# A change to a kernel

A Trainium2 kernel in raw Bass. Each change is traced through the code before it is run; then its result is given, and at the end why.

## The inputs

From the reference program:

~~~python
D_MODEL = 1024
BATCH = 1
SEQ = 1024
DEPTH = 2
N_MIXERS = 2
EPS = 1e-6
ATTN_HEADS = 16
ATTN_KV_HEADS = 4
ATTN_HEAD_DIM = D_MODEL // ATTN_HEADS
ATTN_GROUP = ATTN_HEADS // ATTN_KV_HEADS
WINDOW = 128
BLOCK = 128
ROPE_THETA = 500000.0
ROPE_DIM = ATTN_HEAD_DIM // 4
Q_W = ATTN_HEADS * ATTN_HEAD_DIM
KV_W = ATTN_KV_HEADS * ATTN_HEAD_DIM
MEM_LEN = 256
MEM_HEADS = 4
MEM_HEAD_DIM = 128
MEM_W = MEM_HEADS * MEM_HEAD_DIM
LRU_WIDTH = D_MODEL
LRU_BLOCKS = 8
LRU_BLOCK_DIM = LRU_WIDTH // LRU_BLOCKS
LRU_C = 8.0
CONV_WIDTH = 4
CONV_LEFT = (CONV_WIDTH - 1) // 2
ATTN_IN_W = Q_W + 2 * KV_W + MEM_W
LRU_IN_W = 2 * LRU_WIDTH + MEM_W
MIX_OUT_W = Q_W + MEM_W
D_FF = 4 * D_MODEL
NEG = -1e30
DEPTH_2 = 1
HEAD_DIM = 64
SB_HEADS = 8
SW_HEADS = 8
SW_KV_HEADS = 2
SB_WIDTH = SB_HEADS * HEAD_DIM
SW_WIDTH = SW_HEADS * HEAD_DIM
SW_KV_WIDTH = SW_KV_HEADS * HEAD_DIM
MIX_WIDTH = SB_WIDTH + SW_WIDTH
RMS_EPS = 1e-6
NEG_INF = -1e30
_drawn_inputs = setup_inputs
def setup_inputs(seed=0):
    out = dict(first_inputs(seed))
    for name, value in second_inputs(seed + 1).items():
        if name != "x":
            out[name + "_2"] = value
    return out
def setup_inputs(seed=0):
    import zlib
    import numpy as np
    out = dict(_drawn_inputs(seed))
    spreads = {}
    factors = {'mem_norm': 8.0,
     'attn_sinks': 8.0,
     'lru_ba': 8.0,
     'lru_bx': 8.0,
     'b_ada_2': 8.0,
     'norm_g_2': 8.0,
     'sinks_2': 64.0,
     'final_g_2': 27.767}
    for name, (base, spread) in spreads.items():
        noise = np.random.default_rng([zlib.crc32(name.encode()), seed]).standard_normal(out[name].shape)
        drawn = base * np.exp(spread * noise) if base else spread * noise
        out[name] = __import__('jax').numpy.asarray(drawn.astype(out[name].dtype))
    for name, factor in factors.items():
        out[name] = (out[name] * factor).astype(out[name].dtype)
    return out
~~~

## The kernel

This version passes the check below. Parts that the changes do not touch are left out, as marked.

~~~python
from contextlib import ExitStack
import numpy as np
import concourse.bass as bass
from concourse import mybir
F32 = mybir.dt.float32
F32R = mybir.dt.float32r
BF16 = mybir.dt.bfloat16
I32 = mybir.dt.int32
ALU = mybir.AluOpType
ACT = mybir.ActivationFunctionType
AX = mybir.AxisListType
KB = 1024
VEC = {}
def _vec_layout():
    at = 0
    for name, n in (("mix_norm0", 8), ("mix_norm1", 8), ("mlp_norm0", 8), ("mlp_norm1", 8), ("mem_norm", 8),
                    ("final_norm", 8), ("norm_g_2", 8), ("final_g_2", 8), ("conv_w", 32), ("conv_b", 8),
                    ("ba", 16), ("bx", 16), ("lam", 16), ("c", 8), ("b_ada", 24), ("sinks", 16), ("sinks2", 8)):
# ... lines 19 to 53 left out
    def barrier(self, engines=("pe", "act", "dve", "pool")):
# ... lines 55 to 87 left out
def program(nc, D, out, stop=None, dbg=None):
    ctx = ExitStack()
    with ctx:
        def sb(name, shape, dt=F32):
            return ctx.enter_context(nc.sbuf_tensor(name, shape, dt))
        Q = Queues(nc, ctx)
        def sem(name):
            return ctx.enter_context(nc.semaphore(name))
# ... lines 96 to 103 left out
        def A(o, i, f, *a, **kw):
            return act(lambda e: e.activation(o, i, f, **kw), *a)
        def TT(o, x, y, op, *a):
            return dve(lambda e: e.tensor_tensor(o, x, y, op), *a)
        def STT(o, x, s, y, op0, op1, *a):
            return dve(lambda e: e.scalar_tensor_tensor(out=o, in0=x, scalar=s, in1=y, op0=op0, op1=op1), *a)
# ... lines 110 to 113 left out
        NR, NS, LA = 4, 3, 2
        raw = sb("raw", [128, NR, 1024])
        wsp = sb("wsp", [128, NS, 2, 1024], F32R)
        H = sb("H", [128, 2, 8, 1024], F32R)
# ... lines 118 to 121 left out
        modT = sb("modT", [128, 24])
        sm = sb("sm", [128, 160])
        perm, ident, ones, invf = cf[:, 0:128], cf[:, 128:256], cf[:, 256:384], cf[:, 384:385]
        identb, maskL, maskR, maskD, zerob = (cb[:, i * 128:(i + 1) * 128] for i in range(5))
        PS = ctx.enter_context(nc.psum_tensor("PS", [128, 8, 512], F32))
        free = [[] for _ in range(8)]
        names = [0]
        def place(off, shape, dt=F32):
            names[0] += 1
            with ExitStack() as st:
                if off:
                    st.enter_context(nc.sbuf_tensor(f"pad{names[0]}", [128, int(off) // 4], F32))
                return st.enter_context(nc.sbuf_tensor(f"p{names[0]}", shape, dt))
        def V(name, i=0, n=1):
            return vec[:, VEC[name] + i:VEC[name] + i + n]
        def fz(ap):
            return ap.bitcast(F32)
        order = []
        def blocks(name, idx, pieces=8):
            for i in idx:
                order.append((name, i, pieces))
        blocks("kv0", range(8))
        blocks("kv1", range(8))
        blocks("in0", range(16))
        blocks("out0", range(12))
# ... lines 147 to 155 stand in the diff
            blocks("up1", range(4 * g, 4 * g + 4))
            blocks("dn1", range(4 * g, 4 * g + 4))
        blocks("in2", range(26))
        blocks("out2", range(8))
        s_raw = [sem(f"s_raw{i}") for i in range(NR)]
        loads, splits, uses = {}, {}, {}
        def load(b):
            if b >= len(order) or b in loads:
                return
            name, i, n = order[b]
            loads[b] = Q.dma(s_raw[b % NR], raw[:, b % NR, 0:n * 128], D[name][i, :, :],
                             splits.get(b - NR))
        def split(b):
            if b >= len(order) or b in splits:
                return
            load(b)
            n = order[b][2] * 128
            src = raw[:, b % NR, 0:n]
            h, l = wsp[:, b % NS, 0, 0:n], wsp[:, b % NS, 1, 0:n]
            o1 = A(h, src, ACT.Copy, loads[b], uses.get(b - NS), splits.get(b - NS))
            if order[b][0] in ("in1", "lruw"):
                o2 = pool(lambda e: e.tensor_tensor(l, src, fz(h), ALU.subtract), o1, uses.get(b - NS), loads[b],
                          splits.get(b - NS))
            else:
                o2 = TT(l, src, fz(h), ALU.subtract, o1, uses.get(b - NS), loads[b], splits.get(b - NS))
# ... lines 181 to 213 left out
        c_cb = A(cb[:, :], cb_raw[:, :], ACT.Copy, cbl)
        c_tri = A(triR[:, :, :].rearrange("p a b -> p (a b)"), tri_raw[:, :], ACT.Copy, tril)
        eps_ = 1e-6
        X = place(0, [128, 8, 1024])
        def mm(o, l, r, start, stop, *a, **kw):
            return pe(lambda e: e.matmul(o, l, r, start=start, stop=stop, **kw), *a)
        pair = [0]
        def take_pair():
            p = pair[0]
            pair[0] = (p + 1) % 4
            return p
        def project(name, count, K, rhs, evac, N=1024, first=None):
            later = first
            for n in range(count):
                p = take_pair()
                ps = PS[:, 2 * p:2 * p + 2, :].rearrange("p a b -> p (a b)")
                wait = [free[2 * p], free[2 * p + 1]]
                for k in range(K):
                    wh, wl, ready = piece(name)
                    rh, rl, ops = rhs(k)
                    for i, (w, r) in enumerate(((wh, rh), (wh, rl), (wl, rh))):
                        for c in range(0, N, 512):
                            m = min(512, N - c)
                            op = mm(ps[:, c:c + m], w, r[:, c:c + m], k == 0 and i == 0, k == K - 1 and i == 2,
                                    ready, ops, *wait)
                        wait = []
                    piece_done(op)
                if later:
                    later()
                fr, later = evac(n, p, ps[:, 0:N], op)
                free[2 * p] = free[2 * p + 1] = fr
            if later:
                later()
            return op
        def project_rows(name, C, T, lhs, evac):
            per = 512 // (128 * C)
            nb = T // per
            if nb % 2 == 0:
                ps_ = [take_pair() for _ in range(nb // 2)]
                banks = [b for p in ps_ for b in (2 * p, 2 * p + 1)]
            for x in banks:
                if per > 1:
                    mm(PS[:, x, :], zerob, cb[:, 0:512], True, False, c_cb, free[x], skip_group_check=True)
            for k in range(8):
# ... lines 258 to 266 left out
                for t in range(T):
                    x = banks[t // per]
                    dst = PS[:, x, (t % per) * n:(t % per) * n + n]
                    for i, (l, wi) in enumerate(((hh, 0), (hh, 1), (hl, 0))):
                        op = mm(dst, l[:, t * 128:t * 128 + 128], w[:, wi, :], per == 1 and k == 0 and i == 0,
                                k == 7 and i == 2, ready, ops, free[x] if k == 0 and per == 1 else None,
                                skip_group_check=per > 1)
                piece_done(op)
            view = [PS[:, banks[t // per], (t % per) * C * 128:(t % per + 1) * C * 128] for t in range(T)]
            fr = evac(view, op)
            for x in banks:
                free[x] = fr
        Hops = [None] * 8
        def Hk(k):
            return H[:, 0, k, :], H[:, 1, k, :], Hops[k]
        def prepare(k, src, g, *after):
            hh, hl = H[:, 0, k, :], H[:, 1, k, :]
            a = A(hh, src, ACT.Copy, *after, c_vec, scale=g)
            d = STT(hl, src, g, fz(hh), ALU.mult, ALU.subtract, a, *after)
# ... lines 286 to 288 left out
        class Stats:
            def __init__(self, acc, sqs, start=None):
                self.acc, self.sqs, self.used, self.op, self.start = acc, sqs, [start, start], None, start
            def add(self, k, src, *after, scale=1.0, every=False):
                if k == 0:
                    self.op = A(self.acc, src, ACT.Square, *after, self.start, scale=scale)
                    return
                sq = self.sqs[k % 2]
                a = A(sq, src, ACT.Square, *after, self.used[k % 2], scale=scale)
                if k < 7 or every:
                    self.op = self.used[k % 2] = TT(self.acc, self.acc, sq, ALU.add, a, self.op)
                else:
                    self.op = [self.op, a]
            def total(self, N=1024, one=False):
                p = take_pair()
                ps = PS[:, 2 * p:2 * p + 2, :].rearrange("p a b -> p (a b)")[:, 0:N]
                for c in range(0, N, 512):
                    m = min(512, N - c)
                    o = mm(ps[:, c:c + m], ones, self.acc[:, c:c + m], True, one, self.op, c_cf, free[2 * p],
                           free[2 * p + 1])
                    if not one:
                        o = mm(ps[:, c:c + m], ones, self.sqs[1][:, c:c + m], False, True)
                return p, ps, o
        def rsqrt(R, y, t, M, *after):
            N = M.shape[1]
            ends = []
            for c in range(0, N, 512):
                cs = slice(c, min(N, c + 512))
                ends.append(A(t[:, cs], M[:, cs], ACT.Ln, *after))
            for i, c in enumerate(range(0, N, 512)):
                cs = slice(c, min(N, c + 512))
                ends[i] = A(y[:, cs], t[:, cs], ACT.Exp, ends[i], scale=-0.5)
            for i, c in enumerate(range(0, N, 512)):
                cs = slice(c, min(N, c + 512))
                o = TT(t[:, cs], y[:, cs], y[:, cs], ALU.mult, ends[i])
                o = TT(t[:, cs], t[:, cs], M[:, cs], ALU.mult, o)
                o = TS(t[:, cs], t[:, cs], -0.5, 1.5, ALU.mult, ALU.add, o)
                ends[i] = TT(R[:, cs], y[:, cs], t[:, cs], ALU.mult, o)
            return ends
        def finish(st, R, M, y, t, N=1024):
            p, ps, o = st.total(N)
            m = TS(M, ps, 1.0 / 1024, eps_, ALU.mult, ALU.add, o)
            free[2 * p] = free[2 * p + 1] = [m]
            return rsqrt(R, y, t, M, m)
        bufs = {}
        def buf(off, N=1024):
            if (off, N) not in bufs:
                bufs[off, N] = place(off * KB, [128, N])
            return bufs[off, N][:, :]
        def to_parts(src, dst, count, *ready):
            for k in range(count):
                hh, hl = dst(k)[:2]
                a = A(hh, src(k), ACT.Copy, *ready)
                o = TT(hl, src(k), fz(hh), ALU.subtract, a, *ready)
            return [a, o]
        def attention_units(units, nkmax, off, scale, sink=None):
            Pb = place(off, [128, 2, 4, nkmax])
            PT = place(off + 8 * 4 * nkmax, [128, nkmax // 128, 512])
# ... lines 347 to 352 left out
            def scores(u, j):
                U = units[u]
                nk, hs = U["nk"], 2 * u + j
                if full:
                    b = 2 * (hs % 2)
                    S = PS[:, b:b + 2, 0:nk]
                    fr = free[b] + free[b + 1]
                else:
                    b = hs % 4
                    S = PS[:, b, :].rearrange("p (c k) -> p c k", c=2)[:, :, 0:nk]
                    fr = free[b]
# ... lines 364 to 369 left out
                if sink is not None:
                    sk = U["sink"][:, 2 * j:2 * j + 2]
                    o = STT(nb, mx, scale, sk, ALU.mult, ALU.max, o)
                    o = TS(nb, nb, -1.0, None, ALU.mult, None, o)
                    o2 = TT(es, sk, nb, ALU.add, o)
# ... lines 375 to 379 left out
                free[b] = [a]
                if full:
                    free[b + 1] = [a]
# ... lines 383 to 385 left out
            def normalise(x):
                u, j, nk, sm_, es, rc, a = x
                if sink is not None:
                    a = TT(sm_, sm_, es, ALU.add, a)
# ... lines 390 to 394 left out
            def turn(u, j):
                for kb in range(units[u]["nk"] // 128):
                    b = TB[kb]
                    for i in (2 * j, 2 * j + 1):
                        t_in = Pb[:, u % 2, i, kb * 128:(kb + 1) * 128]
                        t_out = PS[:, b, i * 128:(i + 1) * 128]
                        o = pe(lambda e, t_out=t_out, t_in=t_in: e.transpose(t_out, t_in, ident), probs[2 * u + j],
                               free[b])
# ... lines 403 to 405 left out
            def copies(u):
                pts[u] = []
                for kb in range(units[u]["nk"] // 128):
                    b, dst = TB[kb], PT[:, kb, :]
                    if kb % 2 == 0:
                        c = A(dst, PS[:, b, :], ACT.Copy, tdone[kb], pt_free[kb])
                    else:
                        c = dve(lambda e, dst=dst, b=b: e.tensor_copy(dst, PS[:, b, :]), tdone[kb], pt_free[kb])
                    free[b] = [c]
                    pts[u].append((dst, c))
            def values(u):
                U = units[u]
                ob = OB[(u // U.get("share", 1)) % len(OB)]
                o = U["pv"](pts[u], PS[:, ob, :], free[ob])
                for kb in range(U["nk"] // 128):
                    pt_free[kb] = o
                if "done" in U:
                    free[ob] = U["done"](PS[:, ob, :], o)
            n = len(units)
            pending = None
            for u in range(n + 2):
                for j in range(2):
                    x = scores(u, j) if u < n else None
                    if pending:
                        normalise(pending)
# ... lines 431 to 436 stand in the diff
                            copies(u - 1)
        MH = place(56 * KB, [128, 2, 8, 256], F32R)
        MHops = [None] * 8
        MHk = lambda k: (MH[:, 0, k, :], MH[:, 1, k, :], MHops[k])
        ln_exp()
        mst = Stats(buf(48, 256), [buf(49, 256), buf(50, 256)])
        for k in range(8):
            mst.add(k, MX[:, k, :], mloads[k // 2])
        MR = buf(51, 256)
        mr = finish(mst, MR, buf(52, 256), buf(53, 256), buf(54, 256), 256)
        mtmp = [buf(49, 256), buf(50, 256)]
        mused = [None, None]
        for k in range(8):
            o = STT(mtmp[k % 2], MX[:, k, :], V("mem_norm", k), MR, ALU.mult, ALU.mult, mr, mused[k % 2], c_vec)
            a = A(MH[:, 0, k, :], mtmp[k % 2], ACT.Copy, o)
            mused[k % 2] = TT(MH[:, 1, k, :], mtmp[k % 2], fz(MH[:, 0, k, :]), ALU.subtract, a)
            MHops[k] = [a, mused[k % 2]]
        mends = [a, mused[1], c_cb, c_tri]
        fillers = []
        def filler(n=1):
            for _ in range(min(n, len(fillers))):
                fillers.pop(0)()
# ... lines 459 to 469 left out
        def turns(shift):
            o = TS(kk, t2, 1.0 / TWO_PI, shift, ALU.mult, ALU.add, rope["t"])
            o = TS(kk, kk, MAGIC, None, ALU.add, None, o)
            rope["k"] = TS(kk, kk, MAGIC, None, ALU.subtract, None, o)
        def reduced(shift):
            o = STT(rr, kk, -C1, t2, ALU.mult, ALU.add, rope["k"], rope.get("sin"))
            o = STT(rr, kk, -C2, rr, ALU.mult, ALU.add, o)
            o = STT(rr, kk, -C3, rr, ALU.mult, ALU.add, o)
# ... lines 478 to 485 left out
        def softplus():
            lam = V("lam", 0, 16)
# ... lines 488 to 493 left out
            o = TT(z_, y_, t_, ALU.mult, o)
            o = TT(z2, z_, z_, ALU.mult, o)
            o = TS(s_, z2, 1.0 / 17, 1.0 / 15, ALU.mult, ALU.add, o)
            for d in (13, 11, 9, 7, 5, 3, 1):
                o = TT(s_, s_, z2, ALU.mult, o)
                o = TS(s_, s_, 1.0 / d, None, ALU.add, None, o)
            o = TT(s_, s_, z_, ALU.mult, o)
            o = TS(m_, lam, -1.0, 0.0, ALU.mult, ALU.max, o)
            o = STT(s_, s_, 2.0, m_, ALU.mult, ALU.add, o)
# ... lines 503 to 505 left out
            lamd["ready"] = TS(vec[:, hb:hb + 32], vec[:, hb:hb + 32], 0.5, None, ALU.mult, None, o)
        c4 = sm[:, 64:80]
        nc4 = sm[:, 80:96]
        fillers.append(softplus)
        x_box = {}
        def prepare0(k):
            if k == 0:
                x_box["st"] = Stats(buf(72), [buf(76), buf(92)], [rope["sin"], rope["r"]])
            prepare(k, X0[:, k, :], V("mix_norm0", k), xload[k])
            x_box["st"].add(k, X0[:, k, :], xload[k])
        fillers += [lambda k=k: prepare0(k) for k in range(8)]
        def mem_kv(l, MK, MV):
            ends = []
            def ev(n, p, ps, op):
                ends.append(A(MK[:, n, :], ps, ACT.Copy, op, *mends))
                filler(2)
                return [ends[-1]], None
            project(f"kv{l}", 4, 8, MHk, ev, N=256)
            def evv(views, op):
                for t, v in enumerate(views):
                    ends.append(A(MV[:, t, :], v, ACT.Copy, op, *mends))
                    filler()
# ... lines 528 to 534 stand in the diff
                for half in range(2):
                    def s(i, ps, fr, h=h, half=half):
                        t = half * 4 + i
                        return mm(ps, MQ[:, h, t * 128:(t + 1) * 128], MK[:, h, :], True, True, fr)
                    def pv(pts, ob, fr, h=h):
                        for kb, (pt, c) in enumerate(pts):
                            o = mm(ob, MV[:, kb, h * 128:(h + 1) * 128], pt, kb == 0, kb == 1, c, fr)
                        return o
                    def done(ob, o, h=h, half=half):
                        cs = slice(half * 512, half * 512 + 512)
                        hh, hl = MO[:, 0, h, cs], MO[:, 1, h, cs]
                        a = A(hh, ob, ACT.Copy, o, *mo_free)
# ... lines 547 to 552 stand in the diff
            for n in range(8):
                for kp in range(pairs):
                    kbs = [n + d for d in nbs if 0 <= n + d < 8]
                    for par in range(2):
                        rows = slice(64 * par, 64 * par + 64)
                        def s(i, ps, fr, n=n, kp=kp, kbs=kbs, par=par, rows=rows):
                            q = Qt[rows, kp * tiles + i, n * 128:(n + 1) * 128]
                            o = mm(ps, q, Kt[rows, kp, kbs[0] * 128:(kbs[-1] + 1) * 128], True, False, fr)
                            return bias(n, kbs, kp, par, i, ps)
                        def pv(pts, ob, fr, n=n, kp=kp, kbs=kbs, par=par):
                            for j, (pt, c) in enumerate(pts):
                                st = Vt[:, kbs[j], kp, 64 * par:64 * par + 128]
                                o = mm(ob, st, pt, par == 0 and j == 0, par == 1 and j == len(pts) - 1, c,
                                       fr if par == 0 else None)
                            return o
                        u = dict(nk=128 * len(kbs), s=s, pv=pv, sink=sinkv(kp, par), share=2)
                        if par == 1:
                            u["done"] = lambda ob, o, n=n, kp=kp: outf(n, kp, ob, o)
                        units.append(u)
            return units
        def out_proj(name, K, rhs, evac_op):
            st = Stats(buf(76), [buf(64), buf(68)])
# ... lines 575 to 578 left out
            return st, project(name, 8, K, rhs, ev)
# ... lines 580 to 582 left out
        def mlp(l, st, last_evac, extra=None):
# ... lines 584 to 593 left out
            for g in range(8):
                def up(n, p, ps, op):
                    d = TT(tb, ps, box["R"], ALU.mult, op, box["r"], used[0])
                    o = STT(qb, tb, 0.0, tb, ALU.max, ALU.mult, d, used[1])
                    used[0] = o
                    w = last.get("dn") or u_free
                    a2 = A(U[:, 0, n, :], qb, ACT.Copy, o, w)
                    used[1] = TT(U[:, 1, n, :], qb, fz(U[:, 0, n, :]), ALU.subtract, a2, w)
# ... lines 602 to 605 left out
                last["up"] = project(f"up{l}", 4, 8, Hk, up, first=hook if g == 0 else None)
# ... lines 607 to 610 left out
                def dn(n, p, ps, op, g=g):
                    last["dn"] = op
                    xl[n] = TT(X[:, n, :], X[:, n, :], ps, ALU.add, op, xl[n])
# ... lines 614 to 616 left out
                project(f"dn{l}", 8, 4, rhs, dn)
            return xl
        MK = place(0, [128, 4, 256])
        MV = place(4 * KB, [128, 2, 512])
        mem_kv(0, MK, MV)
# ... lines 622 to 632 left out
        MQ = place(64 * KB, [128, 4, 1024])
# ... lines 634 to 637 left out
        def columns(R, r):
            p = take_pair()
            for t in range(8):
                o = mm(PS[:, 2 * p, t:t + 1], R[0:1, t * 128:(t + 1) * 128], ones[0:1, 0:1], True, True, r,
                       free[2 * p])
            o = dve(lambda e: e.tensor_copy(Rc, PS[:, 2 * p, 0:8]), o)
            free[2 * p] = [o]
# ... lines 645 to 648 left out
        def qk(n, p, ps, op):
            dst = Qt[:, n, :] if n < 8 else Kt[:, n - 8, :]
            a = TT(dst, ps, R, ALU.mult, op, box["r"], rope_ready, *(x_read if n == 0 else []), *mk_sp)
            def later():
                p2 = take_pair()
                ps2 = PS[:, 2 * p2:2 * p2 + 2, :].rearrange("p a b -> p (a b)")
                for c in (0, 512):
                    o = mm(ps2[:, c:c + 512], perm, dst[:, c:c + 512], True, True, a, free[2 * p2], free[2 * p2 + 1])
                x = TT(t2, ps2, St, ALU.mult, o, t2_free[0])
                free[2 * p2] = free[2 * p2 + 1] = [x]
                y = TT(dst, dst, Ct, ALU.mult, a, o)
                t2_free[0] = TT(dst, dst, t2, ALU.add, y, x)
            return [a], later
        project("in0", 10, 8, Hk, qk, first=hook0)
        rc_op = columns(R, box["r"])
        def rows_to(Tv, by_rms, *after):
            def ev(views, op):
                ends = []
                for t, v in enumerate(views):
                    C = v.shape[1] // 128
                    src = v.rearrange("p (c a d) -> p c a d", c=C, a=2)
                    dst = Tv[:, t, :, :].rearrange("p c (a d) -> p c a d", a=3)[:, :, 0:3:2, :]
                    if by_rms:
                        ends.append(TS(dst, src, Rc[:, t:t + 1], None, ALU.mult, None, op, rc_op, *after))
                    elif (t * C // 4) % 2:
                        ends.append(A(dst, src, ACT.Copy, op, *after))
                    else:
                        ends.append(dve(lambda e, dst=dst, src=src: e.tensor_copy(dst, src), op, *after))
                return ends
            return ev
        project_rows("in0", 2, 8, Hk, rows_to(Vt, True, *kv_done))
        def by_R(T, R, r, *after):
            def ev(n, p, ps, op):
                return [TT(T[:, n, :], ps, R, ALU.mult, op, r, *after)], None
            return ev
        project("in0", 4, 8, Hk, by_R(MQ, R, box["r"], *kv_done))
        Q.barrier()
        def bias0(n, kbs, kp, par, i, ps):
            edges = [(kb, maskL if kb < n else maskR) for kb in kbs if kb != n]
            for j, (kb, m_) in enumerate(edges):
                c = kbs.index(kb) * 128
                o = mm(ps[:, c:c + 128], identb, m_, False, j == len(edges) - 1, c_cb)
            return o
        def out0(n, kp, ob, o):
            src = ob.rearrange("p (t q) -> p t q", t=4)
            cs = slice(n * 128, n * 128 + 128)
            hh, hl = H[:, 0, 4 * kp:4 * kp + 4, cs], H[:, 1, 4 * kp:4 * kp + 4, cs]
            a = A(hh, src, ACT.Copy, o)
            return [a, TT(hl, src, fz(hh), ALU.subtract, a, o)]
        def sinkv0(kp, par):
            c = 8 * kp + 4 * par
            return V("sinks", c, 4)
        attention_units(window_units(Qt, Kt, Vt, 2, 4, (-1, 0, 1), out0, bias0, sinkv0), 384, 80 * KB, 0.125, True)
        Q.barrier()
        MO = place(32 * KB, [128, 2, 4, 1024], F32R)
        mem_attention(MQ, MK, MV, MO, 80 * KB)
# ... lines 705 to 708 left out
        def MOk(k):
            return (H[:, 0, k, :], H[:, 1, k, :], None) if k < 8 else (MO[:, 0, k - 8, :], MO[:, 1, k - 8, :], None)
        st, o = out_proj("out0", 12, MOk, lambda n, ps, op: TT(X[:, n, :], X[:, n, :], ps, ALU.add, op, xl0[n]))
        for k in range(8):
            prepare(k, X[:, k, :], V("mlp_norm0", k), o)
        acc = place(80 * KB, [128, 3, 1024])
        ada_raw = place(92 * KB, [128, 1024])
        cond = sm[:, 96:104]
        ct = sm[:, 104:112]
        a = A(ct, V("c", 0, 8), ACT.Tanh, c_vec, scale=0.5)
        o = STT(cond, ct, 1.0, V("c", 0, 8), ALU.add, ALU.mult, a)
        cond_op = TS(cond, cond, 0.5, None, ALU.mult, None, o)
        s_ada = sem("s_ada")
        ada = dict(j=0, op=None, acc=[None] * 3)
        def ada_step():
            j = ada["j"]
            if j >= 24:
                return
            ada["j"] += 1
            k, t = divmod(j, 3)
            ld = Q.dma(s_ada, ada_raw[:, :], D["ada"][j, :, :], ada["op"], *(ends if j == 0 else []))
            if k == 0:
                o = TS(acc[:, t, :], ada_raw[:, :], cond[:, k:k + 1], None, ALU.mult, None, ld, cond_op)
            else:
                o = STT(acc[:, t, :], ada_raw[:, :], cond[:, k:k + 1], acc[:, t, :], ALU.mult, ALU.add, ld,
                        ada["acc"][t])
            ada["op"] = ada["acc"][t] = o
        sp1 = []
        st1 = []
# ... lines 738 to 753 stand in the diff
        MK = place(64 * KB, [128, 4, 256])
        MV = place(68 * KB, [128, 2, 512])
        R = buf(72)
        xcs = [buf(0), buf(92.5)]
        xs = place(4 * KB, [128, 2, 1024], F32R)
        G, gq = buf(12), buf(16)
        trs, tis, Tts, ats = (buf(20), buf(68)), (buf(24), buf(76)), (buf(28), buf(84.5)), (buf(64), buf(88.5))
        xbp = place(80 * KB, [128, 1027])
        L = dict(y=None)
        def hook1():
            L["R"], L["r"] = norm_of(st1[0])
            L["r"] = L["r"] + x_gone
        zp = [dve(lambda e: e.memset(xbp[:, 0:1], 0.0), mod_ready),
              dve(lambda e: e.memset(xbp[:, 1025:1027], 0.0), mod_ready)]
        y_free = Q.last("pe")
        def lru_x(n, p, ps, op):
            xc = xcs[n % 2]
            a = TT(xbp[:, 1:1025], ps, R, ALU.mult, op, L["r"], mod_ready, L.get("conv0"), L.get("conv"))
            b = A(xc, xbp[:, 0:1024], ACT.Identity, a, zp, L.get(("xc", n - 2)), scale=V("conv_w", n),
                  bias=V("conv_b", n))
            L["conv0"] = o = b
# ... lines 775 to 783 stand in the diff
            o = pool(lambda e: e.tensor_scalar(gq, gq, 0.044715, 1.0, ALU.mult, ALU.add), a)
            L["gq"] = pool(lambda e: e.tensor_tensor(gq, gq, G, ALU.mult), o, d)
            return [d], None
        def gates(n):
            gp = []
            for gi in range(4):
                p = take_pair()
                wh, wl, ready = piece("lruw")
                for i, (w, j) in enumerate(((wh, 0), (wh, 1), (wl, 0))):
                    for c in (0, 512):
                        op = mm(PS[:, 2 * p + c // 512, :], w, xs[:, j, c:c + 512], i == 0, i == 2, ready,
                                L["xs"], L["xsh"], free[2 * p], free[2 * p + 1])
                piece_done(op)
                d, i1 = gi // 2, (gi // 2) * 8 + n
                ps = PS[:, 2 * p:2 * p + 2, :].rearrange("p a b -> p (a b)")
                if gi % 2 == 0:
                    a = A(trs[d], ps, ACT.Tanh, op, L.get(("v", d)), L["r"], lam_ready, scale=0.5, bias=V("ba", i1))
                    L["tr"] = a
                else:
                    a = A(tis[d], ps, ACT.Tanh, op, L.get("h"), L["r"], scale=0.5, bias=V("bx", i1))
                    L[("o1", d)] = STT(tis[d], tis[d], 1.0, xcs[n % 2], ALU.add, ALU.mult, a, L["made"])
                    a3 = A(Tts[d], trs[d], ACT.Tanh, L["tr"], L.get(("u", d)), scale=c4[:, i1:i1 + 1],
                           bias=c4[:, i1:i1 + 1])
                    a4 = A(ats[d], trs[d], ACT.Exp, a3, L.get("h"), scale=nc4[:, i1:i1 + 1], bias=nc4[:, i1:i1 + 1])
                    a5 = A(trs[d], ats[d], ACT.Square, a4)
                    L[("a", d)] = a4
                    L[("v", d)] = STT(Tts[d], trs[d], 1.0, Tts[d], ALU.add, ALU.mult, a5)
                free[2 * p] = free[2 * p + 1] = [a]
            L["gates"] = op
            L[("xc", n)] = [L[("o1", 1)], L["xs"], L["xsh"]]
            a = A(gq, gq, ACT.Tanh, L["gq"], scale=0.7978845608028654)
            L["G"] = STT(G, gq, 1.0, G, ALU.add, ALU.mult, a)
            roots = [A(Tts[d], Tts[d], ACT.Sqrt, L[("v", d)], scale=0.25) for d in range(2)]
            for d in range(2):
                u = TT(tis[d], Tts[d], tis[d], ALU.mult, roots[d], L[("o1", d)])
                L[("u", d)] = u
                if d == 0:
                    dst, da, du = Y[:, n, :], ats[0], tis[0]
                else:
                    dst, da, du = tis[1][:, ::-1], ats[1][:, ::-1], tis[1][:, ::-1]
                L[("h", d)] = dve(lambda e, dst=dst, da=da, du=du: e.tensor_tensor_scan(
                    out=dst, data0=da, data1=du, initial=0.0, op0=ALU.mult, op1=ALU.add), u, L[("a", d)], y_free)
# ... lines 826 to 845 stand in the diff
        Hops[:] = [None] * 8
        st, o = out_proj("out1", 12, MOk, lambda n, ps, op: TT(X[:, n, :], X[:, n, :], ps, ALU.add, op, xl1[n]))
        for k in range(8):
            prepare(k, X[:, k, :], V("mlp_norm1", k), o)
        st2 = []
        def after1(n, o, up, u):
            if n == 0:
                st2.append(Stats(buf(76), [buf(64), buf(68)], u))
                st2.append(Stats(buf(80), [buf(84), buf(88)], u))
            st2[0].add(n, X[:, n, :], o, every=True)
            st2[1].add(n, X[:, n, :], o, scale=V("final_norm", n), every=True)
        mlp(1, st, after1)
        up1 = Q.last("pe")
        g2 = sm[:, 112:120]
        o = STT(g2, modT[:, 8:16], 1.0, V("norm_g_2", 0, 8), ALU.add, ALU.mult, mod_ready)
        g2_op = TT(g2, g2, V("final_norm", 0, 8), ALU.mult, o)
        R1, R2, M1, M, y, t = buf(72), buf(92), buf(88), buf(64), buf(68), buf(84)
        p, ps, o = st2[0].total(one=True)
        m = TS(M1, ps, 1.0 / 1024, eps_, ALU.mult, ALU.add, o, st2[1].op)
        free[2 * p] = free[2 * p + 1] = [m]
        p, ps, o = st2[1].total(one=True)
        m1 = TS(M1, M1, eps_, None, ALU.mult, None, m, o)
        m = STT(M, ps, 1.0 / 1024, M1, ALU.mult, ALU.add, o, m1)
        free[2 * p] = free[2 * p + 1] = [m]
# ... lines 870 to 872 left out
        for k in range(8):
            tmp = tm[k % 2]
            o = STT(tmp, X[:, k, :], g2[:, k:k + 1], R2, ALU.mult, ALU.mult, r12, g2_op, tused[k % 2])
            a = A(tmp, tmp, ACT.Identity, o, bias=modT[:, k:k + 1])
            a = A(H[:, 0, k, :], tmp, ACT.Copy, a, up1)
            tused[k % 2] = TT(H[:, 1, k, :], tmp, fz(H[:, 0, k, :]), ALU.subtract, a, up1)
# ... lines 879 to 882 left out
        for k in range(8):
            o = STT(X[:, k, :], X[:, k, :], V("final_norm", k), R1, ALU.mult, ALU.mult, r1, Hops[k])
            sp2.append(Q.dma(None, D["spill"][:, k, :], X[:, k, :], o, xl1[k]))
        SQ = place(32 * KB, [128, 4, 1024])
# ... lines 887 to 892 left out
        def copy_to(T, *after):
            def ev(n, p, ps, op):
                return [A(T[:, n, :], ps, ACT.Copy, op, *after)], None
            return ev
        project("in2", 4, 8, Hk, copy_to(SQ, up1))
        project("in2", 4, 8, Hk, copy_to(SK, up1))
        Q.add("act", None, *sv_free)
        project_rows("in2", 4, 8, Hk, rows_to(SV, False, *sv_free))
# ... lines 901 to 903 left out
        def gate_to(T):
            def ev(n, p, ps, op):
                t = gt[:, n % 2, :]
                a = A(t, ps, ACT.Tanh, op, gfree[n % 2], scale=0.5)
                o = STT(T[:, n, :], t, 1.0, ps, ALU.add, ALU.mult, a)
# ... lines 909 to 911 left out
        project("in2", 4, 8, Hk, gate_to(SG))
# ... lines 913 to 929 left out
        F = [dict() for _ in range(n_s)]
        got = lambda s, key: F[s].get(key) if s >= 0 else None
        def view(s):
            pr, hf, kb, par, top, grp = steps[s]
            c0 = max(0, kb - 4 * hf) * 128
            return (c0, PS[:, ZB[s % 4], c0:512], me[s % 3][:, c0:512], sps[:, s % 3, 0, c0:512],
                    sps[:, s % 3, 1, c0:512], tw[:, s % 3, c0:512], PS[:, AB[par], c0:512])
        def pe_scores(s):
# ... lines 938 to 940 left out
            if kb == top and par == 0:
                ob = OBK[grp % 2]
                mm(PS[:, ob, :], zerob, cb[:, 0:512], True, False, c_cb, free[ob], skip_group_check=True)
            o = mm(z, SK[rows, pr, kb * 128:(kb + 1) * 128], SQ[rows, pr, 512 * hf + c0:512 * hf + 512], True, False,
                   free[ZB[s % 4]], skip_group_check=True)
            if kb >= 4 * hf:
                o = mm(z[:, 0:128], identb, maskD, False, False, c_cb, skip_group_check=True)
            F[s]["qk"] = o
        def pe_cum(s):
            c0, z, m, sh, sl, t, ab = view(s)
            pr, hf, kb, par, top, grp = steps[s]
            if kb == top:
                F[s]["zero"] = mm(PS[:, AB[par], :], zerob, cb[:, 0:512], True, False, c_cb, free[AB[par]],
                                  skip_group_check=True)
            mm(z, triI, sh, False, False, F[s]["sh"], skip_group_check=True)
            F[s]["cum"] = mm(z, triI, sl, False, True, F[s]["sl"], skip_group_check=True)
        def pe_carry(s):
            c0, z, m, sh, sl, t, ab = view(s)
            if steps[s][2] > 0:
                mm(ab, onesN, sh, False, False, F[s]["add"], skip_group_check=True)
                F[s]["carry"] = mm(ab, onesN, sl, False, False, skip_group_check=True)
            else:
                free[AB[steps[s][3]]] = [F[s]["add"]]
                F[s]["carry"] = None
        def pe_values(s):
# ... lines 966 to 968 left out
            o = mm(PS[:, ob, c0:512], SV[:, kb, pr, 64 * par:64 * par + 128], t, False, False, F[s]["w"],
                   skip_group_check=True)
            F[s]["pv"] = o
            if kb == 0 and par == 1:
                cs = slice(512 * hf, 512 * hf + 512)
                free[ob] = [STT(SQ[:, pr, cs], PS[:, ob, :], 0.5, SG[:, pr, cs], ALU.mult, ALU.mult, o)]
        for s in range(n_s + 6):
# ... lines 976 to 981 left out
            if 0 <= v < n_s:
                c0, z, m, sh, sl, t, ab = view(v)
                o = STT(m, z, 0.125, m, ALU.mult, ALU.max, F[v]["ln"])
# ... lines 985 to 987 left out
            if 0 <= v < n_s:
                c0, z, m, sh, sl, t, ab = view(v)
                F[v]["sl"] = TT(sl, m, fz(sh), ALU.subtract, F[v]["sh"], got(v - 3, "carry"), got(v - 3, "cum"))
                pe_cum(v)
            v = s - 4
            if 0 <= v < n_s:
                c0, z, m, sh, sl, t, ab = view(v)
                F[v]["add"] = TT(t, t, ab, ALU.add, F[v]["zc"], got(v - 2, "carry"), F[v].get("zero"))
# ... lines 996 to 998 left out
                F[s]["min"] = TS(m, z, 0.125, 40.0, ALU.mult, ALU.min, F[s]["qk"], got(s - 3, "sl"), got(s - 3, "sh"))
            v = s - 1
            if 0 <= v < n_s:
                c0, z, m, sh, sl, t, ab = view(v)
                o = A(m, m, ACT.Exp, F[v]["min"])
                F[v]["ln"] = A(m, m, ACT.Ln, o, bias=1.0)
            v = s - 4
            if 0 <= v < n_s:
                c0, z, m, sh, sl, t, ab = view(v)
                F[v]["w"] = A(t, t, ACT.Exp, F[v]["add"], scale=0.125)
            v = s - 3
            if 0 <= v < n_s:
                c0, z, m, sh, sl, t, ab = view(v)
                F[v]["zc"] = A(t, z, ACT.Copy, F[v]["cum"], got(v - 3, "pv"))
                free[ZB[v % 4]] = [F[v]["zc"]]
        Q.barrier()
        WQ = place(48 * KB, [128, 4, 1024])
        WK = place(64 * KB, [128, 1, 1024])
        WV = place(68 * KB, [128, 8, 1, 192])
        WG = place(0, [128, 4, 1024])
        wb = place(74 * KB, [128, 8, 256], BF16)
        gt = place(88 * KB, [128, 2, 1024])
# ... lines 1021 to 1033 stand in the diff
            return mm(ps, identb, wb[:, hd, c:256], False, True, wbl)
# ... lines 1035 to 1045 stand in the diff
        Hops[:] = [None] * 8
        st, o = out_proj("out2", 8, Hk, lambda n, ps, op: STT(X[:, n, :], ps, modT[:, 16 + n:17 + n], X[:, n, :],
                                                              ALU.mult, ALU.add, op, xl3[n]))
        R, r = norm_of(st)
        s_out = sem("s_out")
        for k in range(8):
            o = STT(X[:, k, :], X[:, k, :], V("final_g_2", k), R, ALU.mult, ALU.mult, r)
            od = Q.dma(s_out, out[:, k, :], X[:, k, :], o)
        Q.add("sp", None, od, *sp1, *sp2, *mk_sp)
        assert at[0] == len(order), (at, len(order))
        block = ctx.enter_context(nc.Block())
        Q.emit(block)
def _pieces(W):
    K, N = W.shape
    P = W.reshape(K // 128, 128, N // 128, 128).transpose(2, 0, 1, 3).reshape(-1, 128, 128)
    return _pack(P)
def _pack(P, n=8):
    return np.ascontiguousarray(P.reshape(-1, n, 128, 128).transpose(0, 2, 1, 3).reshape(-1, 128, n * 128))
def _rows(W):
    K, N = W.shape
    return _pack(W.reshape(K // 128, 128, N // 128, 128).transpose(0, 2, 1, 3).reshape(-1, 128, 128))
def _down(W):
# ... lines 1068 to 1071 left out
def _constants():
# ... lines 1073 to 1081 left out
    cf = np.concatenate([perm, np.eye(128, dtype=np.float32), np.ones((128, 128), np.float32), invf], axis=1)
# ... lines 1083 to 1092 left out
def kernel(**inputs):
    import concourse.bacc as _bacc
    from concourse.bass_utils import run_bass_kernel_spmd as _run
    I = {k: np.asarray(v) for k, v in inputs.items()}
# ... lines 1097 to 1119 left out
    ada = I["w_ada_2"][0].reshape(8, 128, 3, 1024).transpose(0, 2, 1, 3).reshape(24, 128, 1024)
# ... lines 1121 to 1132 left out
    arrays = {
# ... lines 1134 to 1137 left out
        "out2": out2, "ada": ada,
# ... lines 1139 to 1153 left out
~~~

## The check

Each version is built for the chip and then run in the instruction-level simulator with its race detector on. The run must end, and the outputs must be finite and agree with the reference within bounds. A version can fail by a data race, a semaphore race, a deadlock, NaN or inf, wrong values, a read of memory that it has not written, or a refusal by the build. The simulator fills memory that was never written with NaN and refuses most reads of bytes that still belong to an earlier tile.

## Change 1, to the kernel above

~~~diff
--- before.py
+++ after.py
@@ -147,9 +147,10 @@
         for g in range(8):
             blocks("up0", range(4 * g, 4 * g + 4))
             blocks("dn0", range(4 * g, 4 * g + 4))
+        blocks("in1", [0, 1, 2])
         for n in range(8):
-            blocks("in1", [2 * n, 2 * n + 1])
             blocks("lruw", [n], 4)
+            blocks("in1", [x for x in (2 * n + 3, 2 * n + 4) if x < 16])
         blocks("in1", range(16, 20))
         blocks("out1", range(12))
         for g in range(8):
@@ -431,6 +432,8 @@
                     pending = x
                     if j == 1 and u >= 2:
                         values(u - 2)
+                    if j == 0 and u < n and "side" in units[u]:
+                        units[u]["side"]()
                     if 1 <= u <= n:
                         turn(u - 1, j)
                         if j == 1:
@@ -528,7 +531,8 @@
                 return ends[-2:]
             project_rows(f"kv{l}", 4, 2, MHk, evv)
             return ends
-        def mem_attention(MQ, MK, MV, MO, off, *mo_free):
+        def mem_attention(MQ, MK, MV, MO, off, side=None):
+            mo_free = []
             units = []
             tail = []
             for h in range(4):
@@ -547,6 +551,8 @@
                         d = TT(hl, ob, fz(hh), ALU.subtract, a, o, *mo_free)
                         return [a, d]
                     units.append(dict(nk=256, s=s, pv=pv, done=done))
+                    if side:
+                        units[-1]["side"] = lambda k=h + 4 * half: mo_free.extend(side(k))
             attention_units(units, 256, off, 128 ** -0.5)
         def window_units(Qt, Kt, Vt, pairs, tiles, nbs, outf, bias, sinkv):
             units = []
@@ -738,16 +744,18 @@
         def after0(n, o, up, u):
             if n == 0:
                 st1.append(Stats(buf(76), [buf(64), buf(68)], u))
+            if n == 1:
+                pp = take_pair()
+                for j in range(24):
+                    o = mm(PS[:, 2 * pp, j:j + 1], acc[:, j // 8, (j % 8) * 128:(j % 8) * 128 + 128], ones[:, 0:1], True, True,
+                           free[2 * pp], ada["acc"])
+                ada["mod"] = TT(modT[:, :], PS[:, 2 * pp, 0:24], V("b_ada", 0, 24), ALU.add, o)
+                free[2 * pp] = [ada["mod"]]
             sp1.append(Q.dma(None, D["spill"][:, n, :], X[:, n, :], o))
             prepare(n, X[:, n, :], V("mix_norm1", n), o, up)
             st1[0].add(n, X[:, n, :], o)
         mlp(0, st, after0, ada_step)
-        pp = take_pair()
-        for j in range(24):
-            o = mm(PS[:, 2 * pp, j:j + 1], acc[:, j // 8, (j % 8) * 128:(j % 8) * 128 + 128], ones[:, 0:1], True, True,
-                   free[2 * pp], ada["acc"])
-        mod_ready = TT(modT[:, :], PS[:, 2 * pp, 0:24], V("b_ada", 0, 24), ALU.add, o)
-        free[2 * pp] = [mod_ready]
+        mod_ready = ada["mod"]
         x_gone = sp1 + [h for k in range(8) for h in Hops[k]] + [st1[0].op[0], st1[0].op[1]]
         Y = place(32 * KB, [128, 8, 1024])
         MQ = place(0, [128, 4, 1024])
@@ -775,9 +783,11 @@
             for tap in (1, 2, 3):
                 o = STT(xc, xbp[:, tap:tap + 1024], V("conv_w", tap * 8 + n), xc, ALU.mult, ALU.add, o)
             L["conv"] = L["made"] = o
+            return [a], None
+        def lru_parts(n):
+            xc, o = xcs[n % 2], L["made"]
             L["xsh"] = A(xs[:, 0, :], xc, ACT.Copy, o, L.get("gates"))
             L["xs"] = TT(xs[:, 1, :], xc, fz(xs[:, 0, :]), ALU.subtract, L["xsh"], L.get("gates"))
-            return [a], None
         def lru_g(n, p, ps, op):
             d = TT(G, ps, R, ALU.mult, op, L["r"], L.get("y"))
             a = A(gq, G, ACT.Square, d, L.get("G"))
@@ -826,20 +836,22 @@
             o = pool(lambda e: e.tensor_tensor(Y[:, n, :], Y[:, n, :], tis[1], ALU.add), L[("h", 0)], L[("h", 1)])
             L["h"] = [L[("h", 0)], o]
             L["late"] = lambda: L.update(y=STT(Y[:, n, :], Y[:, n, :], 0.5, G, ALU.mult, ALU.mult, o, L["G"]))
+        project("in1", 1, 8, Hk, lambda _, p, ps, op: lru_x(0, p, ps, op), first=hook1)
+        lru_parts(0)
         for n in range(8):
-            project("in1", 1, 8, Hk, lambda _, p, ps, op, n=n: lru_x(n, p, ps, op), first=hook1 if n == 0 else None)
-            if n:
-                L["late"]()
             project("in1", 1, 8, Hk, lambda _, p, ps, op, n=n: lru_g(n, p, ps, op))
+            if n < 7:
+                project("in1", 1, 8, Hk, lambda _, p, ps, op, n=n: lru_x(n + 1, p, ps, op))
             gates(n)
-        L["late"]()
+            if n < 7:
+                lru_parts(n + 1)
+            L["late"]()
         project("in1", 4, 8, Hk, by_R(MQ, R, L["r"], L["y"], L["G"], L["gates"], L[("xc", 7)], L[("xc", 6)]))
         L["mk"] = [Q.dma(None, MK[:, :, :], D["mk"], *mk_sp, L["y"]), Q.dma(None, MV[:, :, :], D["mv"], L["y"])]
         Q.barrier()
-        h_ready = to_parts(lambda k: Y[:, k, :], Hk, 8)
         MO = place(32 * KB, [128, 2, 4, 1024], F32R)
         Q.add("pe", None, *L["mk"])
-        mem_attention(MQ, MK, MV, MO, 80 * KB, *h_ready)
+        mem_attention(MQ, MK, MV, MO, 80 * KB, lambda k: to_parts(lambda _: Y[:, k, :], lambda _: Hk(k), 1))
         ends = Q.barrier()
         ln_exp()
         xl1 = [Q.dma(None, X[:, k, :], D["spill"][:, k, :], sp1[k], *ends) for k in range(8)]
@@ -1021,13 +1033,14 @@
         gfree[:] = [None, None]
         wb_raw = place(80 * KB, [128, 8, 256])
         wbl = Q.dma(None, wb_raw[:, :, :], D["swb"], *Q.barrier())
-        wbl = A(wb[:, :, :], wb_raw[:, :, :], ACT.Copy, wbl)
         pool(lambda e: e.memset(WV[:, :, :, 64:128], 0.0))
         project("in2", 4, 8, Hk, copy_to(WQ))
+        wbl = A(wb[:, :, :], wb_raw[:, :, :], ACT.Copy, wbl)
         project("in2", 1, 8, Hk, copy_to(WK))
         project_rows("in2", 1, 8, Hk, rows_to(WV, False))
         project("in2", 4, 8, Hk, gate_to(WG))
         Q.barrier()
+        to_parts(lambda k: SQ[:, k, :], Hk, 4)
         def bias2(n, kbs, kp, par, i, ps):
             hd = 4 * par + i
             c = 0 if len(kbs) == 2 else 128
@@ -1035,11 +1048,13 @@
         def out2(n, kp, ob, o):
             cs = slice(n * 128, n * 128 + 128)
             src = ob.rearrange("p (t q) -> p t q", t=4)
-            return [STT(WQ[:, :, cs], src, 0.5, WG[:, :, cs], ALU.mult, ALU.mult, o)]
+            o = STT(WQ[:, :, cs], src, 0.5, WG[:, :, cs], ALU.mult, ALU.mult, o)
+            a = A(H[:, 0, 4:8, cs], WQ[:, :, cs], ACT.Copy, o)
+            TT(H[:, 1, 4:8, cs], WQ[:, :, cs], fz(H[:, 0, 4:8, cs]), ALU.subtract, a)
+            return [o]
         attention_units(window_units(WQ, WK, WV, 1, 4, (-1, 0), out2, bias2, lambda kp, par: V("sinks2", 4 * par, 4)),
                         256, 80 * KB, 0.125, True)
         Q.barrier()
-        to_parts(lambda k: SQ[:, k, :] if k < 4 else WQ[:, k - 4, :], Hk, 8)
         ends = Q.barrier()
         ln_exp()
         xl3 = [Q.dma(None, X[:, k, :], D["spill"][:, k, :], sp2[k], *ends) for k in range(8)]
~~~

### Trace

1. Hunks in order.
- Weight order: `in1` blocks 0, 1, 2 first, then `lruw` n, then `in1` 2n+3 and 2n+4 under 16. Touches `raw`/`wsp` slots.
- `attention_units`: calls `units[u]["side"]()` at j == 0.
- `mem_attention`: `mo_free` becomes a local list, filled by `side(k)` with k = h + 4*half.
- `after0`: the 24 ada matmuls and the `modT` add move to n == 1; one PSUM pair, `modT`, `free`, the name `o`.
- `mod_ready = ada["mod"]`.
- `lru_x` split; `lru_parts` writes `xs`.
- LRU loop: `lru_x(n + 1)` runs ahead of `gates(n)`; `L["late"]` comes after the gates.
- Second memory attention: `to_parts` on `Y` becomes per-unit side work into `H`.
- `wbl` cast moves after the WQ projection.
- `to_parts` of `SQ` moves ahead of the last attention; `out2` writes `H[:, 0/1, 4:8, cs]`; the final `to_parts` is dropped.

2. Weight order. Does consumption match? List: 0, 1, 2, w0, 3, 4, w1, 5, 6, w2, ..., w5, 13, 14, w6, 15, w7, 16..19. The code takes x0 = 0; n=0: g0 = 1, x1 = 2, w0; n=1: g1 = 3, x2 = 4, w1; n=6: g6 = 13, x7 = 14, w6; n=7: g7 = 15, w7. With x at even and g at odd blocks as before, each one agrees. The MQ projection takes 16..19. Closed.

3. Side calls and `mo_free`. `MO` and `Y` both sit at 32 KiB and span 32 KiB: `MO[:, 0, h]` covers `Y[h]` and `MO[:, 1, h]` covers `Y[4+h]`. Is each Y block read before being overwritten? Unit u = 2h + half carries side k = h + 4*half. `done` for u = 2h is emitted at trip 2h+2, j = 1, inside `values(u - 2)`. By then sides of units 2h and 2h+1 (k = h and h+4) are issued and their ops are in `mo_free`. For h=0 that is trip 2, with Y[0] and Y[4] read at trips 0 and 1. For h=3, unit 6 reaches `done` at trip 8, after side 7 at trip 7. `*mo_free` is expanded when `done` runs, so both A and TT hold these waits. The lambda's default argument freezes k. Closed. `H` was last read by the `in1` projections, ahead of `Q.barrier()`.

4. `after0`, n == 0. `st1` gets its Stats; `sp1.append(Q.dma(..., X[:, 0, :], o))` waits on the parameter `o`. In `dn`, the update of X is `xl[n] = TT(X[:, n, :], X[:, n, :], ps, ALU.add, op, xl[n])`, on the Vector engine. The call of `last_evac` is in omitted lines; the first use of `o`, as the only wait of the spill and as the wait passed to the Square on the same X block, shows that `o` stands for that update.

5. `after0`, n == 1. The pair comes from `take_pair()`. If dn block 0 has pair q, block 1 has q+1 and pp = q+2. Its last user is up block 2 of g = 7, so `free[2 * pp]` names that evacuation. Only bank 2pp is written, and it is waited for; afterwards `free[2 * pp] = [ada["mod"]]`. No bank fault. Are all three accumulators complete? The place where `ada_step` is called is left out, so nothing is concluded from it.

6. Same block, name `o`. The loop assigns `o = mm(PS[:, 2 * pp, j:j + 1], ...)` 24 times. In the old program that statement was in the outer scope; here `o` is the parameter of `after0`. What do the following lines wait on at n == 1? They are `Q.dma(None, D["spill"][:, n, :], X[:, n, :], o)`, `prepare(n, X[:, n, :], V("mix_norm1", n), o, up)` and `st1[0].add(n, X[:, n, :], o)`. All three now receive the twenty-fourth matmul on the tensor engine, not the update of `X[:, 1, :]`.

7. Does that matmul imply the update anyway? Its waits are `free[2 * pp]` (an up evacuation, earlier on the Vector queue than the X[1] add) and `ada["acc"]` (adds of ada rows, which do not read X). It reads `acc` and `ones`. On the tensor queue it follows the dn matmuls of block 1, and that is exactly what the X[1] add itself waits for (`op`). So the 24 small matmuls and the Vector add start from the same event and run side by side; neither waits on the other.

8. Could another wait close it? `up` is `last["up"]`, a tensor engine op from before dn. `c_vec` is a load. On the Scalar queue, the preceding work in `after0(0)` waits on the X[0] add only. `ada["mod"]` is a Vector op behind the X[1] add, but the spill DMA, the Copy in `prepare` and the Square do not name it. The DMA wait is likewise a tensor engine count. The Trainium skill's architecture overview says the engines run in parallel and are ordered only through semaphores, and that unsynchronised access to one memory is a hazard. So the Vector write of `X[:, 1, :]` is unordered with the Scalar Copy read, the Scalar Square read and the DMA read. Followed to a failure.

9. n == 2 and later: `o` is a fresh parameter and the branch is not taken. Only block 1 is affected, and it is affected on every build.

10. LRU pipeline. `lru_x(n+1)` writes `xcs[(n+1) % 2]` after `L.get(("xc", n - 1))`, set by `gates(n - 1)`, which covers the last readers of that buffer. `xbp` is guarded by `conv0` and `conv`. `gates(n)` reads `xcs[n % 2]`; its wait `L["made"]` now names the later conv n+1, behind conv n on the Vector queue, and already issued, so no cycle. `lru_parts(n + 1)` waits `L["gates"]` of n before rewriting `xs`. `G` in `lru_g(n)` waits `L["y"]` from the late step of n-1. `("xc", n)` picks up the parts of n, since parts n+1 come later. Closed.

11. Tail. `wb` (74 to 78 KiB) lies beyond WV (68 to 74); `wb_raw` (80 to 88) meets nothing written there until the barrier. `wbl` is rebound before `bias2` runs. `out2` writes H columns per n after the barrier that follows the last `in2` projection, and k = 4..7 of all 8 n are filled before `out_proj`'s barrier. `to_parts` of `SQ` fills k = 0..3. Nothing found.

12. Weighing. The queues, weight order and `MO` reuse hold. The rebinding of `o` in `after0` drops the only edge from the X[1] update to three readers, on any schedule. This comes in the first MLP, ahead of the other restructured parts; possible stale values would follow from it, but a race detector meets the unordered pair first. The forecast is a data race on `X[:, 1, :]`.

Verdict before the run: it fails with a data race (chance of passing: 4 in 100).

### Result

The version failed with a data race.

~~~text
RaceCondition: Single-core race (core 0)
READ(p6) without proper synchronization with prior op WRITE(p6) which is DVE instruction #1121, but this READ is only synchronized with DVE instructions through #1119. The current op is SDMA packets on HWDGE queue of SP (qSPDynamicHW) engines 0,1,2,3,4,5,6,7,8,9,10,11,12,13,14,15 (#163 on engine 0).
Prior Instruction I-6731 : DVE TensorTensor wait:S[s_pe]>=376 out=[dt.float32@p6_set+1024:[[8192, 128], [1, 1024]]] in=[dt.float32@p6_set+1024:[[8192, 128], [1, 1024]], dt.float32@PS_set+1024:[[4096, 128], [1, 1024]]] op=AluOpType.add  update:S[s_dve]++1
Current Instruction I-438 :  SP DMACopy wait:S[s_pe]>=377 out=[dt.float32@spill_dram_set+1024:[[8192, 128], [1, 1024]]] in=[dt.float32@p6_set+1024:[[8192, 128], [1, 1024]]] queue=qSPDynamicHW mode=Copy oob_is_err=True cce_op=AluOpType.bypass single_packet=False ant_dge_precooked=True  update:S[s_one29]+=16
~~~

## Trying a fix

Steps 6 to 8 found this fault: I-6731, DVE #1121, writes `X[:, 1, :]` after `s_pe` 376, while spill DMA I-438 waits for the small matmuls at 377 and is synchronized with DVE only through #1119. Giving their result its own name returns the parameter `o` to all three readers.

~~~diff
--- before.py
+++ after.py
@@ -748,7 +748,7 @@
                 pp = take_pair()
                 for j in range(24):
-                    o = mm(PS[:, 2 * pp, j:j + 1], acc[:, j // 8, (j % 8) * 128:(j % 8) * 128 + 128], ones[:, 0:1], True, True,
+                    am = mm(PS[:, 2 * pp, j:j + 1], acc[:, j // 8, (j % 8) * 128:(j % 8) * 128 + 128], ones[:, 0:1], True, True,
                            free[2 * pp], ada["acc"])
-                ada["mod"] = TT(modT[:, :], PS[:, 2 * pp, 0:24], V("b_ada", 0, 24), ALU.add, o)
+                ada["mod"] = TT(modT[:, :], PS[:, 2 * pp, 0:24], V("b_ada", 0, 24), ALU.add, am)
                 free[2 * pp] = [ada["mod"]]
             sp1.append(Q.dma(None, D["spill"][:, n, :], X[:, n, :], o))
~~~

The DMA, the Copy and Vector op in `prepare`, and the Square again wait for the update of `X[:, 1, :]`, while the `modT` add still waits for the twenty-fourth matmul. No buffer or bank changes. The remaining risk is a hidden fault: the calls of `ada_step` are left out, so all 24 must likely precede n == 1 of the last group. The LRU order, the `MO` reuse and the tail recount cleanly, so a pass is likely. Chance of passing: 88 in 100.

The patched version passed the check.

The pass confirms that the waits on `o` order the accesses to block 1 of X again, and that the values agree; the patched version was not run on a chip. The patch cures the fault, adds no wait beyond the intended ones and gives up no part of the change. The cause's "all three readers" falls short: `prepare` also issues `STT(hl, src, g, ...)` with `*after`, so four accesses receive `o`. That all `ada_step` calls come before n == 1 rested on left-out lines.

## Why change 1 failed

The Trainium skill's architecture overview gives the deciding rule: engines are ordered only by semaphores, and unsynchronised access to one memory is a real hazard. Before the change, the loop stood after `mlp(0, st, after0, ada_step)`, in the outer scope, and could not rebind the parameter. A chip could spill or use a stale block 1 of X (not run).

The trace in hindsight. The forecast of a data race was right, and step 6 decided it, with step 7 bearing it out. Step 12 is incomplete in "to three readers": the `STT` in `prepare` lost its named wait too, but it still stands behind the add in the Vector queue, a place that is not itself a wait for the add's completion, while the Copy, the Square and the DMA run elsewhere. Step 8 is false in "waits on the X[0] add only": that work also waits on `up`, `c_vec` and the Stats start. Step 4, and step 8's reading of `up`, rest on left-out lines. Step 5 left open whether `ada_step` has finished by n == 1; the patched version keeps the moved block and its values agree, so the simulator accepted it, as it did the reordering in steps 2, 3, 10 and 11.

To carry over. When a block moves from an outer scope into a callback, check each name it assigns against the callback's parameters, and see which operation later waits then receive.
